# Moving the MoE token gather and its evacuation from a pre-loop prologue and pass tail to the top of each expert pass

A Trainium2 kernel in raw Bass, reviewed for correctness before it was run.

## The reference

~~~python
import jax, jax.numpy as jnp
from jax import lax
import numpy as np
D_MODEL = 1024
BATCH = 1
SEQ = 256
DEPTH = 2
CHUNK = 64
N_META = 16
POOL_WINDOWS = (2, 4, 8, 16)
N_POOL_GROUPS = len(POOL_WINDOWS)
POOL_GROUP = D_MODEL // N_POOL_GROUPS
CONV_WIDTH = 3
D_FF = 7 * D_MODEL // 2
N_EXPERTS = 8
TOP_K = 2
EPS = 1e-6
N_POOL_LAYERS = (DEPTH + 1) // 2
N_CONV_LAYERS = DEPTH // 2
kernel_name = "hybrid_pool_shortconv_moe_encoder"
def rms_norm(x, g):
    xf = x.astype(jnp.float32)
    y = xf * lax.rsqrt(jnp.mean(xf * xf, axis=-1, keepdims=True) + EPS)
    return (y * g.astype(jnp.float32)).astype(x.dtype)
def pool_mixer(h, w_grp, scale):
    T = h.shape[1]
    hf = h.astype(jnp.float32)
    cs = jnp.cumsum(hf, axis=1)
    pos = jnp.arange(1, T + 1, dtype=jnp.float32)[:, None]
    outs = []
    for g, w in enumerate(POOL_WINDOWS):
        sl = slice(g * POOL_GROUP, (g + 1) * POOL_GROUP)
        c = cs[..., sl]
        lower = jnp.pad(c, ((0, 0), (w, 0), (0, 0)))[:, :T]
        mean = (c - lower) / jnp.minimum(pos, float(w))
        d = (mean - hf[..., sl]).astype(h.dtype)
        outs.append(jnp.einsum('btc,cd->btd', d, w_grp[g]))
    return jnp.concatenate(outs, axis=-1) * scale
def conv_mixer(h, w_in, conv_k, w_out):
    bcv = jnp.einsum('btd,de->bte', h, w_in)
    b, c, v = jnp.split(bcv, 3, axis=-1)
    u = c * v
    y = lax.conv_general_dilated(
        u, conv_k[:, None, :], window_strides=(1,), padding=[(CONV_WIDTH - 1, 0)],
        dimension_numbers=('NWC', 'WIO', 'NWC'), feature_group_count=u.shape[-1])
    return jnp.einsum('btd,de->bte', b * y, w_out)
def swiglu(h, w_gate, w_up, w_down):
    a = jnp.einsum('btd,df->btf', h, w_gate)
    u = jnp.einsum('btd,df->btf', h, w_up)
    return jnp.einsum('btf,fd->btd', jax.nn.silu(a) * u, w_down)
def moe_swiglu(h, router, w_gate, w_up, w_down):
    logits = jnp.einsum('btd,de->bte', h, router).astype(jnp.float32)
    top_v, top_i = lax.top_k(logits, TOP_K)
    top_w = jax.nn.softmax(top_v, axis=-1)
    gates = jnp.sum(jax.nn.one_hot(top_i, N_EXPERTS, dtype=jnp.float32) * top_w[..., None], axis=-2)
    gates = gates.astype(h.dtype)
    out = jnp.zeros_like(h)
    for e in range(N_EXPERTS):
        out = out + gates[..., e:e + 1] * swiglu(h, w_gate[e], w_up[e], w_down[e])
    return out
def setup_inputs(seed: int = 0) -> dict:
    key = jax.random.key(seed)
    ks = jax.random.split(key, 20)
    D, F, E, G, Dg = D_MODEL, D_FF, N_EXPERTS, N_POOL_GROUPS, POOL_GROUP
    Lp, Lc = N_POOL_LAYERS, N_CONV_LAYERS
    nrm = lambda k, s, sc: jax.random.normal(k, s, jnp.float32) * sc
    gain = lambda k, s: 1.0 + 0.05 * jax.random.normal(k, s, jnp.float32)
    return {
        "x": nrm(ks[0], (BATCH, SEQ, D), 1.0),
        "meta_tokens": nrm(ks[1], (N_META, D), 1.0),
        "pool_norm": gain(ks[2], (Lp, D)),
        "pool_w": nrm(ks[3], (Lp, G, Dg, Dg), Dg ** -0.5),
        "pool_scale": gain(ks[4], (Lp, D)),
        "dense_norm": gain(ks[5], (Lp, D)),
        "dense_w_gate": nrm(ks[6], (Lp, D, F), D ** -0.5),
        "dense_w_up": nrm(ks[7], (Lp, D, F), D ** -0.5),
        "dense_w_down": nrm(ks[8], (Lp, F, D), F ** -0.5),
        "conv_norm": gain(ks[9], (Lc, D)),
        "conv_w_in": nrm(ks[10], (Lc, D, 3 * D), D ** -0.5),
        "conv_kernel": nrm(ks[11], (Lc, CONV_WIDTH, D), CONV_WIDTH ** -0.5),
        "conv_w_out": nrm(ks[12], (Lc, D, D), D ** -0.5),
        "moe_norm": gain(ks[13], (Lc, D)),
        "moe_router": nrm(ks[14], (Lc, D, E), D ** -0.5),
        "moe_w_gate": nrm(ks[15], (Lc, E, D, F), D ** -0.5),
        "moe_w_up": nrm(ks[16], (Lc, E, D, F), D ** -0.5),
        "moe_w_down": nrm(ks[17], (Lc, E, F, D), F ** -0.5),
        "final_norm": gain(ks[18], (D,)),
    }
def reference(x, meta_tokens, pool_norm, pool_w, pool_scale, dense_norm, dense_w_gate, dense_w_up,
              dense_w_down, conv_norm, conv_w_in, conv_kernel, conv_w_out, moe_norm, moe_router,
              moe_w_gate, moe_w_up, moe_w_down, final_norm):
    B = x.shape[0]
    meta = jnp.broadcast_to(meta_tokens[None].astype(x.dtype), (B, N_META, x.shape[-1]))
    h = jnp.concatenate([meta, x], axis=1)
    for i in range(DEPTH):
        j = i // 2
        if i % 2 == 0:
            h = h + pool_mixer(rms_norm(h, pool_norm[j]), pool_w[j], pool_scale[j])
            h = h + swiglu(rms_norm(h, dense_norm[j]), dense_w_gate[j], dense_w_up[j], dense_w_down[j])
        else:
            h = h + conv_mixer(rms_norm(h, conv_norm[j]), conv_w_in[j], conv_kernel[j], conv_w_out[j])
            h = h + moe_swiglu(rms_norm(h, moe_norm[j]), moe_router[j], moe_w_gate[j], moe_w_up[j],
                               moe_w_down[j])
    out = rms_norm(h, final_norm)
    return out[:, N_META:]
_drawn_inputs = setup_inputs
def setup_inputs(seed=0):
    import zlib
    import numpy as np
    out = dict(_drawn_inputs(seed))
    spreads = {}
    factors = {}
    for name, (base, spread) in spreads.items():
        noise = np.random.default_rng([zlib.crc32(name.encode()), seed]).standard_normal(out[name].shape)
        drawn = base * np.exp(spread * noise) if base else spread * noise
        out[name] = __import__('jax').numpy.asarray(drawn.astype(out[name].dtype))
    for name, factor in factors.items():
        out[name] = (out[name] * factor).astype(out[name].dtype)
    return out
~~~

## The kernel before

This version passed the check below.

Parts that the change does not touch are left out, as marked.

~~~python
from contextlib import ExitStack
import concourse.bass as bass
from concourse import mybir
ACT = mybir.ActivationFunctionType
ALU = mybir.AluOpType
AX_X = mybir.AxisListType.X
F32 = mybir.dt.float32
F32R = mybir.dt.float32r
I32 = mybir.dt.int32
U32 = mybir.dt.uint32
P = 128
def build_encoder(nc, x, meta_tokens, pool_norm, pool_w, pool_scale, dense_norm, dense_w_gate,
                  dense_w_up, dense_w_down, conv_norm, conv_w_in, conv_kernel, conv_w_out,
                  moe_norm, moe_router, moe_w_gate, moe_w_up, moe_w_down, final_norm, out):
    SEQ, D = x.shape[1], x.shape[2]
    N_META = meta_tokens.shape[0]
    T = SEQ + N_META
    F = dense_w_gate.shape[2]
    E = moe_router.shape[2]
    TAPS = conv_kernel.shape[1]
    GROUPS, GW = pool_w.shape[1], pool_w.shape[2]
    WINDOWS = (2, 4, 8, 16)
    EPS = 1e-6
    KD = D // P
    KF = F // P
    NS = SEQ + TAPS - 1
    OLD = T - NS
    TT = SEQ // P
    STEPS = F // 512
    assert (KD, TT, GW, GROUPS, E, KF, STEPS, TAPS) == (8, 2, 256, 4, 8, 28, 7, 3)
    RING = 7
    GRAN, SUB = 2048, 1024
    G_GU = 1
    G_DN = G_GU + 2 * KF // 2
    G_CI = G_DN + KF // 2
    G_CO = G_CI + 3 * D // 256
    G_MOE = G_CO + D // 256
    PASS_G = 6 * STEPS
    PASS_S = 2 * PASS_G
    Q_MOE = 2 * G_MOE
    LEAD = 4
    M_LEAD = 6
    N_BANDS = 3 * len(WINDOWS) + 6
    BEHIND = 5
    assert PASS_S % RING == 0 and KF % RING == 0
    SPARE = 3
    ring_order = [(G_MOE + i) % RING for i in range(RING)]
# ... lines 48 to 51 left out
    def expert_granule(q):
        ahead, r = divmod(q - 2 * G_MOE, PASS_S)
        return r // 2, ahead
    with ExitStack() as ctx:
        def sem(name):
            return ctx.enter_context(nc.semaphore(name))
# ... lines 58 to 65 left out
        A_RAW, A_HI, A_LO = region(RING * GRAN * 4), region(RING * SUB * 4), region(RING * SUB * 4)
        A_AH, A_AL = region(KF * NS * 4), region(KF * NS * 4)
        A_NH, A_NL = region(KD * NS * 4), region(KD * NS * 4)
        A_XN, A_X = region(KD * T * 4), region(KD * T * 4)
# ... lines 70 to 74 left out
        X = place("X", A_X, [P, KD, T], F32)
# ... lines 76 to 84 left out
        band = place("band", A_AH, [P, len(WINDOWS) + 1, T], F32)
        hn_hi = place("hn_hi", A_AH, [P, TT, D], F32R)
        hn_lo = place("hn_lo", A_AL, [P, TT, D], F32R)
        xg_hi = place("xg_hi", A_AH + 8192, [P, KD, P], F32R)
        xg_lo = place("xg_lo", A_AL + 8192, [P, KD, P], F32R)
# ... lines 90 to 125 left out
        ps = ctx.enter_context(nc.psum_tensor("ps", [P, 8, 512], F32))
        TURNS = ((0, 0), (1, 0), (0, 1), (1, 1))
        RT_BANK, HT_BANK = (0, 1, 4, 5), (2, 3, 0, 1)
        PN, PS, DN, CN, MN, CK = 0, KD, 2 * KD, 3 * KD, 4 * KD, 5 * KD
# ... lines 130 to 145 left out
        arena_zero, rT_ready, racc_done, hnT_ready, hn_hi_done, hn_lo_done = (
            sem("arena_zero"), sem("rT_ready"), sem("racc_done"), sem("hnT_ready"), sem("hn_hi_done"), sem("hn_lo_done"))
        xg_done, lg_ready, mask_done, pos_ready, dlog, elog, route_done = (
            sem("xg_done"), sem("lg_ready"), sem("mask_done"), sem("pos_ready"), sem("dlog"),
            sem("elog"), sem("route_done"))
        t_ready, gath_ready, comb_ready, pt_ready = (
            sem("t_ready"), sem("gath_ready"),
            sem("comb_ready"), sem("pt_ready"))
        silu_done, mul_done, mTh_done, mTl_done, yh_done, yl_done = (
            sem("silu_done"), sem("mul_done"), sem("mTh_done"), sem("mTl_done"), sem("yh_done"), sem("yl_done"))
        xgh_done, xgl_done, pT_done, gs_done, pick_done, comb_added = (
            sem("xgh_done"), sem("xgl_done"), sem("pT_done"), sem("gs_done"), sem("pick_done"), sem("comb_added"))
        rn_done, gates_done, count_ready = sem("rn_done"), sem("gates_done"), sem("count_ready")
        ss_fin, rt_fin, o_done = sem("ss_fin"), sem("rt_fin"), sem("o_done")
# ... lines 160 to 174 left out
        def turn_after(s):
            return 12 * s + 11 if s < STEPS - 1 else PASS_S - 5
        block = ctx.enter_context(nc.Block())
        @block.sync
        def _(sp):
# ... lines 180 to 182 left out
            sp.dma_start(tok[0:T - 2 * P, 2, :], x[0, 2 * P - N_META:SEQ, :]).then_inc(tok_in[2], 16)
            def load(g, turns, src, dst_pat, **sizes):
                if g >= RING or not isinstance(turns, int):
                    sp.wait_ge(lo_done, 2 * (g - RING) + 2 + 2 * RING * turns)
                fill(g % RING, src, dst_pat, **sizes)
            def fill(slot, src, dst_pat, **sizes):
                sp.dma_start(raw[slot][:, :].rearrange(dst_pat, **sizes), src).then_inc(raw_full[slot], 16)
            def slot_free(j, t):
                slot = expert_slot[j]
                before_j = [i for i in range(j) if expert_slot[i] == slot]
                if before_j:
                    sp.wait_ge(lo_done, Q_MOE + 2 * before_j[-1] + 2 + PASS_S * t)
                elif not isinstance(t, int):
                    last = [i for i in range(PASS_G) if expert_slot[i] == slot][-1]
                    sp.wait_ge(lo_done, Q_MOE + 2 * last + 2 - PASS_S + PASS_S * t)
                elif slot < RING:
                    sp.wait_ge(lo_done, 2 * (G_MOE + j - RING) + 2)
# ... lines 200 to 253 left out
            expert(0)
            sp.wait_ge(route_done, 1)
            n_pass = sp.value_load(npass[0:1, 0:1], min_val=E, max_val=2 * E)
            with sp.Fori(1, n_pass) as t:
# ... lines 258 to 266 left out
        def _(pool):
# ... lines 268 to 285 left out
            for i, w in enumerate(windows):
                banded(pool.memset(band[:, i, :], 1.0 / w))
            assert WINDOWS[-1] == OLD + 2 and WINDOWS[-2] <= OLD
            pool.wait_ge(bands, made[0])
            banded(pool.memset(band[:, wide, OLD:OLD + 1], 1.0 / (OLD + 1)))
# ... lines 291 to 310 left out
        def _(act):
            act.sem_inc(silu_done, 1)
            act.sem_inc(pT_done, 1)
            prm_src = [(pool_norm, 1), (pool_scale, 1), (dense_norm, 1), (conv_norm, 1), (moe_norm, 1)]
            row = 0
            for src, _ in prm_src:
                act.dma_start(param_rows[row:row + KD, :], src[0].rearrange("(c p) -> c p", p=P)).then_inc(prm_in, 16)
                row += KD
            act.dma_start(param_rows[row:row + TAPS * KD, :],
# ... lines 320 to 399 left out
            while q < Q_MOE:
                hi(q)
                q += 1
            def residual_out(i):
                tt, h = TURNS[i]
                act.wait_ge(rT_ready, i + 1)
                nc.scalar.activation(racc[:, tt, 512 * h:512 * h + 512], ps[:, RT_BANK[i], :],
                                     ACT.Copy).then_inc(racc_done, 1)
            for i in range(KD // 2):
                for c in (2 * i, 2 * i + 1):
                    act.wait_ge(x_new, 2 * KD + c + 1)
                    nc.scalar.activation(xn_sq[:, c, :], X[:, c, N_META:T], ACT.Square).then_inc(sq_done, 1)
                if i < M_LEAD // 2:
                    hi(q)
                    hi(q + 1)
                    q += 2
            residual_out(0)
            residual_out(1)
            act.wait_ge(ss_ready, 3)
            nc.scalar.activation(rstd, ps[:, 7, 0:TT], ACT.Sqrt, bias=eps, scale=1.0 / D).then_inc(rt_done, 1)
            act.wait_ge(rn_done, 1)
            for i, (tt, h) in enumerate(TURNS):
                act.wait_ge(hnT_ready, i + 1)
                nc.scalar.activation(hn_hi[:, tt, 512 * h:512 * h + 512], ps[:, HT_BANK[i], :],
                                     ACT.Copy, scale=rstd[:, tt:tt + 1]).then_inc(hn_hi_done, 1)
            residual_out(2)
            residual_out(3)
            act.wait_ge(dlog, 1)
            nc.scalar.activation(gw[:, 1, :], gw[:, 0, :], ACT.Exp).then_inc(elog, 1)
            nc.scalar.activation(warm[:, 0:1], eps, ACT.Silu)
            act.wait_ge(hnT_ready, 2 * TT)
            act.dma_start(gfin[:, :], final_norm.rearrange("(a d) -> a d", a=1).to_broadcast([P, D])).then_inc(gfin_in, 16)
            def gathered(t):
                act.wait_ge(gath_ready, 3 * t + 1)
                nc.scalar.activation(xg_hi[:, :, :], ps[:, 6:8, :], ACT.Copy).then_inc(xgh_done, 1)
            def y_high(t):
                act.wait_ge(sub_done, Q_MOE + PASS_S * (t + 1))
                act.wait_ge(gs_done, 1 + t + 1)
                for h in range(2):
                    nc.scalar.activation(y_hi[:, 512 * h:512 * h + 512], ps[:, 4 + h, :], ACT.Copy,
                                         scale=slot_gate).then_inc(yh_done, 1)
            gathered(0)
            act.wait_ge(route_done, 1)
            n_pass = act.value_load(npass[0:1, 0:1], min_val=E, max_val=2 * E)
            with act.Fori(0, n_pass) as t:
                turns = t * (PASS_S // (2 * RING))
                for r in range(M_LEAD, PASS_S + M_LEAD):
                    for s in range(STEPS):
                        if r == up_step(s) + 4 + BEHIND:
                            act.wait_ge(sub_done, Q_MOE + PASS_S * t + up_step(s) + 4)
                            act.wait_ge(mul_done, 1 + STEPS * t + s)
                            nc.scalar.activation(silu_m[:, :], ps[:, 0, :], ACT.Silu).then_inc(silu_done, 1)
                        if r == turn_after(s) + 1 + (BEHIND if s < STEPS - 1 else 3):
                            act.wait_ge(t_ready, STEPS * t + s + 1)
                            nc.scalar.activation(mT_hi[:, :, :], ps[:, 2, :], ACT.Copy).then_inc(mTh_done, 1)
                    if r == up_end(2) + 1 + BEHIND:
                        act.wait_ge(pt_ready, t + 1)
                        nc.scalar.activation(pickT[:, :, :], ps[:, 3, 0:TT * P], ACT.Copy).then_inc(pT_done, 1)
                    if r == PASS_S + 3:
                        gathered(t + 1)
                    if r == PASS_S + 4:
                        y_high(t)
                    hi(Q_MOE + r, turns, t)
            nc.scalar.activation(warm[:, 1:2], eps, ACT.Sqrt)
            for tt in range(TT):
                act.wait_ge(comb_added, TT * n_pass + tt + 1)
                nc.scalar.activation(junk[:, :], racc[:, tt, :], ACT.Square, accum_out=ssum[:, tt:tt + 1]).then_inc(ss_fin, 1)
                act.wait_ge(ss_fin, tt + 1)
                nc.scalar.activation(rstd[:, tt:tt + 1], ssum[:, tt:tt + 1], ACT.Sqrt, bias=eps,
                                     scale=1.0 / D).then_inc(rt_fin, 1)
        @block.vector
        def _(dve):
            dve.sem_inc(dmul, 1)
            dve.sem_inc(dhid_lo, 1)
            dve.sem_inc(mul_done, 1)
            dve.sem_inc(gs_done, 1)
            dve.sem_inc(yl_done, 2)
            steps = [0]
            def link(ins):
                steps[0] += 1
                ins.then_inc(dve_step, 1)
                dve.wait_ge(dve_step, steps[0])
            def lo(q, turns=0):
                dve.wait_ge(hi_done, q + 1 + 2 * RING * turns)
                nc.vector.tensor_tensor(w_lo[:, q % RING, :],
                                        raw_sub(q),
                                        w_hi[:, q % RING, :].bitcast(F32), ALU.subtract).then_inc(lo_done, 1)
            def residual_lo(nn, c):
                gain = (DN, CN)[nn - 1]
                dve.wait_ge(nh_done, KD * nn + c + 1)
                nc.vector.scalar_tensor_tensor(out=n_lo[:, c, :], in0=X[:, c, OLD:T], scalar=prm[:, gain + c:gain + c + 1],
                                               in1=n_hi[:, c, :].bitcast(F32), op0=ALU.mult,
                                               op1=ALU.subtract).then_inc(nl_done, 1)
            def inverse(nn):
                dve.wait_ge(rt_done, nn)
                nc.vector.reciprocal(rs[:, :, :], rs[:, :, :]).then_inc(rs_done, 1)
                dve.wait_ge(rs_done, nn)
            dve.wait_ge(trt_done, 1)
            nc.vector.reciprocal(tss, tss).then_inc(trs_done, 1)
            dve.wait_ge(trs_done, 1)
            nc.vector.tensor_scalar(tok_n[:, 1, :], tok[:, 1, :], tss[:, 1:2], None, ALU.mult).then_inc(tn_dve, 1)
            R = T - 2 * P
# ... lines 502 to 611 left out
            for c in range(KD):
# ... lines 613 to 619 left out
                nc.vector.tensor_scalar(xg32[:, c, :], X[:, c, N_META:T], prm[:, MN + c:MN + c + 1], None,
                                        ALU.mult).then_inc(xg_done, 1)
                if c % 2 and c < M_LEAD:
                    lo(Q_MOE + c - 1)
                    lo(Q_MOE + c)
# ... lines 625 to 643 left out
            def normed_lo(i):
                tt, h = TURNS[i]
                at_ = slice(512 * h, 512 * h + 512)
                dve.wait_ge(hn_hi_done, i + 1)
                nc.vector.scalar_tensor_tensor(out=hn_lo[:, tt, at_], in0=ps[:, HT_BANK[i], :],
                                               scalar=rstd[:, tt:tt + 1], in1=hn_hi[:, tt, at_].bitcast(F32),
                                               op0=ALU.mult, op1=ALU.subtract).then_inc(hn_lo_done, 1)
            normed_lo(0)
# ... lines 652 to 654 left out
                                                scalar=1.0, in1=mask[:, :, :], op0=ALU.add, op1=ALU.mult))
            nc.vector.tensor_scalar(slot_of[:, :, E:2 * E], rank[:, :, :], -1.0 - P, None, ALU.add)
            link(nc.vector.tensor_scalar(slot_of[:, :, 0:E], rank[:, :, :], -1.0, None, ALU.add))
            def make_pick(t):
                for tt in range(TT):
                    ins = nc.vector.tensor_scalar(pick[:, tt, :], iota[:, :], slot_of[:, tt, bass.ds(t, 1)], None,
                                                  ALU.is_equal)
                ins.then_inc(pick_done, 1)
            make_pick(0)
            dve.wait_ge(count_ready, 1)
            link(nc.vector.tensor_reduce(cmax, ps[:, 7, 0:E], AX_X, ALU.max))
            link(nc.vector.tensor_scalar(cmax, cmax, float(P), float(E), ALU.is_gt, ALU.mult))
            nc.vector.tensor_scalar(npass[:, :], cmax, float(E), None, ALU.add).then_inc(route_done, 1)
            for i in range(1, 2 * TT):
                normed_lo(i)
            dve.wait_ge(elog, 1)
            link(nc.vector.tensor_scalar(gw[:, 2, :], gw[:, 1, :], 1.0, None, ALU.add))
            link(nc.vector.reciprocal(gw[:, 2, :], gw[:, 2, :]))
            link(nc.vector.tensor_tensor(gw[:, 3, :], gw[:, 1, :], gw[:, 2, :], ALU.mult))
            for tt in range(TT):
                link(nc.vector.tensor_scalar(gates[:, tt, :], oh1[:, tt, :], gw[:, 2, tt:tt + 1], None, ALU.mult))
                nc.vector.scalar_tensor_tensor(out=gates[:, tt, :], in0=oh2[:, tt, :], scalar=gw[:, 3, tt:tt + 1],
                                               in1=gates[:, tt, :], op0=ALU.mult, op1=ALU.add).then_inc(gates_done, 1)
            def gathered(t):
                for h, bank in enumerate((0, 3)):
                    dve.wait_ge(gath_ready, 3 * t + 2 + h)
                    nc.vector.tensor_copy(xg_lo[:, 4 * h:4 * h + 4, :],
                                          ps[:, bank, :].rearrange("p (k t) -> p k t", k=4)).then_inc(xgl_done, 1)
            def y_low(t):
                for h in range(2):
                    at_ = slice(512 * h, 512 * h + 512)
                    dve.wait_ge(yh_done, 2 * t + h + 1)
                    nc.vector.scalar_tensor_tensor(out=y_lo[:, at_], in0=ps[:, 4 + h, :], scalar=slot_gate,
                                                   in1=y_hi[:, at_].bitcast(F32), op0=ALU.mult,
                                                   op1=ALU.subtract).then_inc(yl_done, 1)
            def combined(t):
                for tt in range(TT):
                    b = (6, 2)[tt]
                    dve.wait_ge(comb_ready, TT * t + tt + 1)
                    nc.vector.tensor_tensor(racc[:, tt, :], ps[:, b:b + 2, :].rearrange("p a n -> p (a n)"),
                                            racc[:, tt, :], ALU.add).then_inc(comb_added, 1)
            gathered(0)
            dve.wait_ge(route_done, 1)
            n_pass = dve.value_load(npass[0:1, 0:1], min_val=E, max_val=2 * E)
            with dve.Fori(0, n_pass) as t:
                turns = t * (PASS_S // (2 * RING))
                for r in range(M_LEAD, PASS_S + M_LEAD):
                    if r == 11:
                        combined(t)
                    for s in range(STEPS):
                        if r == up_end(s) + BEHIND:
                            dve.wait_ge(silu_done, 1 + STEPS * t + s + 1)
                            dve.wait_ge(sub_done, Q_MOE + PASS_S * t + up_end(s) + 1)
                            nc.vector.tensor_tensor(hid_m[:, :], silu_m[:, :], ps[:, 1, :], ALU.mult).then_inc(mul_done, 1)
                        if r == turn_after(s) + (BEHIND if s < STEPS - 1 else 3):
                            dve.wait_ge(mTh_done, STEPS * t + s + 1)
                            nc.vector.tensor_tensor(mT_lo[:, :, :], ps[:, 2, :].rearrange("p (k t) -> p k t", k=4),
                                                    mT_hi[:, :, :].bitcast(F32), ALU.subtract).then_inc(mTl_done, 1)
                    if r == up_end(2) + BEHIND:
                        dve.wait_ge(pT_done, 1 + t + 1)
                        nc.vector.tensor_copy(slot_gate, ps[:, 3, TT * P:TT * P + 1]).then_inc(gs_done, 1)
                        make_pick(t + 1)
                    if r == PASS_S + 2:
                        gathered(t + 1)
                    if r == PASS_S + 4:
                        y_low(t)
                    lo(Q_MOE + r, turns)
            combined(n_pass)
            dve.wait_ge(gfin_in, 16)
            for tt in range(TT):
                dve.wait_ge(rt_fin, tt + 1)
                link(nc.vector.reciprocal(rstd[:, tt:tt + 1], rstd[:, tt:tt + 1]))
                nc.vector.scalar_tensor_tensor(out=racc[:, tt, :], in0=racc[:, tt, :], scalar=rstd[:, tt:tt + 1],
                                               in1=gfin[:, :], op0=ALU.mult, op1=ALU.mult).then_inc(o_done, 1)
        @block.tensor
        def _(pe):
            mm = nc.tensor.matmul
            def use(q, turns=0):
                pe.wait_ge(lo_done, q + 1 + 2 * RING * turns)
            def features(bank, n, sub_col, q, mov_hi, mov_lo, first, last):
                wh = w_hi[:, q % RING, sub_col:sub_col + P]
                wl = w_lo[:, q % RING, sub_col:sub_col + P]
                mm(ps[:, bank, 0:n], wh, mov_hi, start=first, stop=False)
                mm(ps[:, bank, 0:n], wh, mov_lo, start=False, stop=False)
                return mm(ps[:, bank, 0:n], wl, mov_hi, start=False, stop=last)
            def mean_square(nn, bank):
                for c in range(KD):
                    pe.wait_ge(sq_done, KD * (nn - 1) + c + 1)
                    last = mm(ps[:, bank, 0:NS], ones[:, :], xn[:, c * T:c * T + NS], start=(c == 0), stop=(c == KD - 1))
                last.then_inc(ss_ready, 1)
            pe.wait_ge(consts, 8)
            for a in range(2):
                pe.wait_ge(tok_in[a], 32 if a == 0 else 16)
                for h in range(2):
                    for k in range(4):
                        c = 4 * h + k
                        last = nc.tensor.transpose(ps[:, 2 * a + h, k * P:(k + 1) * P], tok[:, a, c * P:(c + 1) * P], ident[:, :])
                    last.then_inc(xT_ready, 1)
            R = T - 2 * P
            pe.wait_ge(tok_in[2], 16)
            for c in range(KD):
                last = nc.tensor.transpose(ps[:, 4, c * R:(c + 1) * R], tok[0:R, 2, c * P:(c + 1) * P], ident[0:R, 0:R])
            last.then_inc(xT_ready, 1)
            pe.wait_ge(prm_in, 16 * 6)
            nc.tensor.transpose(ps[:, 6, 0:64], param_rows[:, :], ident[0:64, 0:64]).then_inc(xT_ready, 1)
# ... lines 760 to 783 left out
            with pe.Fori(0, 2) as it:
                for n in range(STEPS):
# ... lines 786 to 790 left out
                    for part in range(2):
                        for s in range(2):
                            use(q, 2 * it)
                            for m in range(2):
                                for k in range(4):
                                    c = 4 * s + k
                                    if n == 0 and part == 0:
                                        pe.wait_ge(nl_done, KD + c + 1)
                                    last = features(b + 2 * part + m, NS, k * 256 + m * P, q, n_hi[:, c, :], n_lo[:, c, :],
# ... lines 800 to 803 left out
            for half in range(2):
                pe.wait_ge(dmul, 1 + 2 * STEPS - 1 + half)
                for i in range(2 * STEPS):
# ... lines 807 to 809 left out
                    for c in range(4):
                        for k in range(2):
                            f = 2 * i + k
                            last = features((4 * half + c + 4) % 8, NS, k * 512 + c * P, q, hid_hi[:, f, :], hid_lo[:, f, :],
                                            f == 0, f == KF - 1)
                        if i == 2 * STEPS - 1 and c < 3:
                            last.then_inc(dn_ready, 1)
                    last.then_inc(sub_done, 1)
# ... lines 818 to 820 left out
            for j in range(KD // 2):
                for part in range(3):
                    for s in range(2):
                        use(q)
                        if j and s == 0:
                            pe.wait_ge((c_taken, u_made, z_made)[part], j)
                        for m in range(2):
                            for k in range(4):
                                c = 4 * s + k
                                if j == 0 and part == 0 and m == 0:
                                    pe.wait_ge(nl_done, 2 * KD + c + 1)
                                last = features(2 * part + m, NS, k * 256 + m * P, q, n_hi[:, c, :], n_lo[:, c, :],
# ... lines 833 to 835 left out
            def statistics(pair):
                for c in (2 * pair, 2 * pair + 1):
                    pe.wait_ge(sq_done, 2 * KD + max(c, 1) + 1)
                    for tt in range(TT):
                        last = mm(ps[:, 7, tt:tt + 1], xn_sq[:, c, tt * P:(tt + 1) * P], ones[:, 0:1],
                                  start=(c == 0 and tt == 0), stop=(c == KD - 1), skip_group_check=True)
                if pair == KD // 2 - 1:
                    last.then_inc(ss_ready, 1)
                for c in (2 * pair, 2 * pair + 1):
                    pe.wait_ge(xg_done, c + 1)
                    for tt in range(TT):
                        last = mm(ps[:, 6, tt * E:(tt + 1) * E], xg32[:, c, tt * P:(tt + 1) * P], r32[:, c, :],
                                  start=(c == 0 and tt == 0), stop=(c == KD - 1), skip_group_check=True)
                if pair == KD // 2 - 1:
                    last.then_inc(lg_ready, 1)
            def turn(src, first, i, banks, ready):
                tt, h = TURNS[i]
                for k in range(4):
                    col = first + tt * P
                    last = nc.tensor.transpose(ps[:, banks[i], k * P:(k + 1) * P], src[:, 4 * h + k, col:col + P], ident[:, :])
                last.then_inc(ready, 1)
            for i in range(KD // 2):
                if i == 1:
                    pe.wait_ge(z_made, KD // 2)
                for s in range(2):
                    use(q)
                    for m in range(2):
                        for k in range(4):
                            c = 4 * s + k
                            if i == 0 and m == 0:
                                pe.wait_ge(z_lo_done, c // 2 + 1)
                            last = features((2 * i + m + 6) % 8, SEQ, k * 256 + m * P, q, hid_hi[:, c, 0:SEQ],
                                            hid_lo[:, c, 0:SEQ], c == 0, c == KD - 1)
                        if s == 1 and m == 0:
                            last.then_inc(co_ready, 1)
                    last.then_inc(sub_done, 1)
                    q += 1
                    if i and s == (i < 3):
                        if i == 1:
                            pe.wait_ge(rout_in, 16)
                        statistics(i - 1)
                        if i == 2:
                            turn(X, N_META, 0, RT_BANK, rT_ready)
                            turn(X, N_META, 1, RT_BANK, rT_ready)
            for i in range(2 * TT):
                if i == 2:
                    statistics(KD // 2 - 1)
                if i >= 2:
                    pe.wait_ge(racc_done, i - 1)
                turn(xg32, 0, i, HT_BANK, hnT_ready)
            turn(X, N_META, 2, RT_BANK, rT_ready)
            turn(X, N_META, 3, RT_BANK, rT_ready)
            pe.wait_ge(mask_done, 1)
            for tt in range(TT):
                o = ps[:, 6, 32 + tt * E:32 + (tt + 1) * E]
                for s in range(tt):
                    mm(o, ones[:, :], mask[:, s, :], start=(s == 0), stop=False)
                last = mm(o, before[:, :], mask[:, tt, :], start=(tt == 0), stop=True)
            last.then_inc(pos_ready, 1)
            for tt in range(TT):
                last = mm(ps[:, 7, 0:E], ones[:, :], mask[:, tt, :], start=(tt == 0), stop=(tt == TT - 1))
            last.then_inc(count_ready, 1)
            def gather(t):
                for src, banks in ((hn_hi, (6, 7)), (hn_lo, (0, 3))):
                    if src is hn_lo and isinstance(t, int):
                        pe.wait_ge(hn_lo_done, 2 * TT)
                    for c in range(KD):
                        if src is hn_hi and c == KD // 2 and isinstance(t, int):
                            pe.wait_ge(route_done, 1)
                        for tt in range(TT):
                            last = mm(ps[:, banks[c // 4], (c % 4) * P:(c % 4 + 1) * P], src[:, tt, c * P:(c + 1) * P],
                                      pick[:, tt, :], start=(tt == 0), stop=(tt == TT - 1))
                        if c == KD - 1 or (src is hn_lo and c == KD // 2 - 1):
                            last.then_inc(gath_ready, 1)
            def combine(t):
                pe.wait_ge(pT_done, 1 + t)
                for h in range(2):
                    pe.wait_ge(yl_done, 2 * t + h + 1)
                    for tt in range(TT):
                        o = ps[:, (6, 2)[tt] + h, :]
                        mm(o, pickT[:, tt, :], y_hi[:, 512 * h:512 * h + 512], start=True, stop=False)
                        last = mm(o, pickT[:, tt, :], y_lo[:, 512 * h:512 * h + 512], start=False, stop=True)
                        if h == 1:
                            last.then_inc(comb_ready, 1)
            def stream(bank, q, turns, piece, k, tok_hi, tok_lo, first, last_one):
                o = ps[:, bank, :]
                wh = w_hi[:, q % RING, piece * 512:piece * 512 + 512]
                wl = w_lo[:, q % RING, piece * 512:piece * 512 + 512]
                mm(o, tok_hi, wh, start=first, stop=False)
                mm(o, tok_hi, wl, start=False, stop=False)
                return mm(o, tok_lo, wh, start=False, stop=last_one)
            pe.wait_ge(pick_done, 1)
            pe.wait_ge(hn_hi_done, 2 * TT)
            gather(0)
            pe.wait_ge(arena_zero, 3)
            pe.wait_ge(racc_done, 4)
            n_pass = pe.value_load(npass[0:1, 0:1], min_val=E, max_val=2 * E)
            with pe.Fori(0, n_pass) as t:
                turns = t * (PASS_S // (2 * RING))
                r = 0
                def up_like(bank):
                    nonlocal r
                    for i in range(4):
                        q = Q_MOE + r
                        use(q, turns)
                        if r == 2:
                            pe.wait_ge(xgl_done, 2 * t + 2)
                        for k in range(2):
                            c = 2 * i + k
                            last = stream(bank, q, turns, k, k, xg_hi[:, c, :], xg_lo[:, c, :], c == 0, c == KD - 1)
                        last.then_inc(sub_done, 1)
                        r += 1
                def turn_hidden(s):
                    pe.wait_ge(mul_done, 1 + STEPS * t + s + 1)
                    if s == 0:
                        pe.wait_ge(comb_added, TT * t + TT)
                    for k in range(4):
                        last = nc.tensor.transpose(ps[:, 2, k * P:(k + 1) * P], hid_m[:, k * P:(k + 1) * P], ident[:, :])
                    last.then_inc(t_ready, 1)
                def down(s):
                    nonlocal r
                    pe.wait_ge(mTl_done, STEPS * t + s + 1)
                    for k in range(4):
                        q = Q_MOE + r
                        use(q, turns)
                        for h in range(2):
                            last = stream(4 + h, q, turns, h, k, mT_hi[:, k, :], mT_lo[:, k, :], s == 0 and k == 0,
                                          s == STEPS - 1 and k == 3)
                        last.then_inc(sub_done, 1)
                        r += 1
                for s in range(STEPS):
                    if s == 0:
                        pe.wait_ge(xgh_done, t + 1)
                        pe.wait_ge(xgl_done, 2 * t + 1)
                    pe.wait_ge(silu_done, 1 + STEPS * t + s)
                    up_like(0)
                    if s >= 1:
                        turn_hidden(s - 1)
                    pe.wait_ge(mul_done, 1 + STEPS * t + s)
                    up_like(1)
                    if s == 0:
                        combine(t)
                    if s == 2:
                        pe.wait_ge(comb_added, TT * t + TT)
                        pe.wait_ge(gates_done, TT)
                        for tt in range(TT):
                            nc.tensor.transpose(ps[:, 3, tt * P:(tt + 1) * P], pick[:, tt, :].bitcast(F32), ident[:, :])
                        for tt in range(TT):
                            last = mm(ps[:, 3, TT * P:TT * P + 1], pick[:, tt, :].bitcast(F32),
                                      gates[:, tt, bass.ds(t % E, 1)], start=(tt == 0), stop=(tt == TT - 1))
                        last.then_inc(pt_ready, 1)
                    if s >= 1:
                        down(s - 1)
                pe.wait_ge(pick_done, t + 2)
                pe.wait_ge(pT_done, 1 + t + 1)
                pe.wait_ge(gs_done, 1 + t + 1)
                pe.wait_ge(silu_done, 1 + STEPS * t + STEPS)
                turn_hidden(STEPS - 1)
                gather(t + 1)
                down(STEPS - 1)
            combine(n_pass)
_INS = ["x", "meta_tokens", "pool_norm", "pool_w", "pool_scale", "dense_norm", "dense_w_gate", "dense_w_up",
        "dense_w_down", "conv_norm", "conv_w_in", "conv_kernel", "conv_w_out", "moe_norm", "moe_router",
        "moe_w_gate", "moe_w_up", "moe_w_down", "final_norm"]
def kernel(**inputs):
    import numpy as np
    import concourse.bacc as bacc
    from concourse import mybir as mb
    from concourse.bass_utils import run_bass_kernel_spmd
    nc = bacc.Bacc("TRN2", target_bir_lowering=False, num_devices=1)
    arrays, args = {}, []
    for name in _INS:
        a = np.ascontiguousarray(inputs[name])
        arrays[name] = a
        args.append(nc.dram_tensor(name, a.shape, mb.dt.from_np(a.dtype), kind="ExternalInput").ap())
    o = nc.dram_tensor("out", arrays["x"].shape, mb.dt.from_np(arrays["x"].dtype), kind="ExternalOutput").ap()
    build_encoder(nc, *args, o)
    r = run_bass_kernel_spmd(nc, [arrays], core_ids=[0])
    return r.results[0]["out"]
~~~

## The change

Each pass of the MoE loop needs its tokens gathered by `gather(t)` on the tensor engine and split by `gathered(t)` on the scalar and vector engines. The earlier version ran the first gather before the loop and prefetched the next pass's gather at the end of each trip. This version puts one gather and one evacuation at the head of every trip, with waits on `pick_done`, `pT_done`, `gs_done` and `silu_done` expressed in `t`. That removes the special first case and the unused gather after the last pass.

~~~diff
--- before.py
+++ after.py
@@ -437,13 +437,13 @@
                 act.wait_ge(gs_done, 1 + t + 1)
                 for h in range(2):
                     nc.scalar.activation(y_hi[:, 512 * h:512 * h + 512], ps[:, 4 + h, :], ACT.Copy,
                                          scale=slot_gate).then_inc(yh_done, 1)
-            gathered(0)
             act.wait_ge(route_done, 1)
             n_pass = act.value_load(npass[0:1, 0:1], min_val=E, max_val=2 * E)
             with act.Fori(0, n_pass) as t:
                 turns = t * (PASS_S // (2 * RING))
+                gathered(t)
                 for r in range(M_LEAD, PASS_S + M_LEAD):
                     for s in range(STEPS):
                         if r == up_step(s) + 4 + BEHIND:
                             act.wait_ge(sub_done, Q_MOE + PASS_S * t + up_step(s) + 4)
@@ -454,10 +454,8 @@
                             nc.scalar.activation(mT_hi[:, :, :], ps[:, 2, :], ACT.Copy).then_inc(mTh_done, 1)
                     if r == up_end(2) + 1 + BEHIND:
                         act.wait_ge(pt_ready, t + 1)
                         nc.scalar.activation(pickT[:, :, :], ps[:, 3, 0:TT * P], ACT.Copy).then_inc(pT_done, 1)
-                    if r == PASS_S + 3:
-                        gathered(t + 1)
                     if r == PASS_S + 4:
                         y_high(t)
                     hi(Q_MOE + r, turns, t)
             nc.scalar.activation(warm[:, 1:2], eps, ACT.Sqrt)
@@ -692,13 +690,13 @@
                     b = (6, 2)[tt]
                     dve.wait_ge(comb_ready, TT * t + tt + 1)
                     nc.vector.tensor_tensor(racc[:, tt, :], ps[:, b:b + 2, :].rearrange("p a n -> p (a n)"),
                                             racc[:, tt, :], ALU.add).then_inc(comb_added, 1)
-            gathered(0)
             dve.wait_ge(route_done, 1)
             n_pass = dve.value_load(npass[0:1, 0:1], min_val=E, max_val=2 * E)
             with dve.Fori(0, n_pass) as t:
                 turns = t * (PASS_S // (2 * RING))
+                gathered(t)
                 for r in range(M_LEAD, PASS_S + M_LEAD):
                     if r == 11:
                         combined(t)
                     for s in range(STEPS):
@@ -713,10 +711,8 @@
                     if r == up_end(2) + BEHIND:
                         dve.wait_ge(pT_done, 1 + t + 1)
                         nc.vector.tensor_copy(slot_gate, ps[:, 3, TT * P:TT * P + 1]).then_inc(gs_done, 1)
                         make_pick(t + 1)
-                    if r == PASS_S + 2:
-                        gathered(t + 1)
                     if r == PASS_S + 4:
                         y_low(t)
                     lo(Q_MOE + r, turns)
             combined(n_pass)
@@ -896,13 +892,11 @@
                 last = mm(ps[:, 7, 0:E], ones[:, :], mask[:, tt, :], start=(tt == 0), stop=(tt == TT - 1))
             last.then_inc(count_ready, 1)
             def gather(t):
                 for src, banks in ((hn_hi, (6, 7)), (hn_lo, (0, 3))):
-                    if src is hn_lo and isinstance(t, int):
+                    if src is hn_lo:
                         pe.wait_ge(hn_lo_done, 2 * TT)
                     for c in range(KD):
-                        if src is hn_hi and c == KD // 2 and isinstance(t, int):
-                            pe.wait_ge(route_done, 1)
                         for tt in range(TT):
                             last = mm(ps[:, banks[c // 4], (c % 4) * P:(c % 4 + 1) * P], src[:, tt, c * P:(c + 1) * P],
                                       pick[:, tt, :], start=(tt == 0), stop=(tt == TT - 1))
                         if c == KD - 1 or (src is hn_lo and c == KD // 2 - 1):
@@ -923,17 +917,20 @@
                 wl = w_lo[:, q % RING, piece * 512:piece * 512 + 512]
                 mm(o, tok_hi, wh, start=first, stop=False)
                 mm(o, tok_hi, wl, start=False, stop=False)
                 return mm(o, tok_lo, wh, start=False, stop=last_one)
-            pe.wait_ge(pick_done, 1)
             pe.wait_ge(hn_hi_done, 2 * TT)
-            gather(0)
             pe.wait_ge(arena_zero, 3)
             pe.wait_ge(racc_done, 4)
             n_pass = pe.value_load(npass[0:1, 0:1], min_val=E, max_val=2 * E)
             with pe.Fori(0, n_pass) as t:
                 turns = t * (PASS_S // (2 * RING))
                 r = 0
+                pe.wait_ge(pick_done, t + 1)
+                pe.wait_ge(pT_done, 1 + t)
+                pe.wait_ge(gs_done, 1 + t)
+                pe.wait_ge(silu_done, 1 + STEPS * t)
+                gather(t)
                 def up_like(bank):
                     nonlocal r
                     for i in range(4):
                         q = Q_MOE + r
@@ -985,14 +982,9 @@
                                       gates[:, tt, bass.ds(t % E, 1)], start=(tt == 0), stop=(tt == TT - 1))
                         last.then_inc(pt_ready, 1)
                     if s >= 1:
                         down(s - 1)
-                pe.wait_ge(pick_done, t + 2)
-                pe.wait_ge(pT_done, 1 + t + 1)
-                pe.wait_ge(gs_done, 1 + t + 1)
-                pe.wait_ge(silu_done, 1 + STEPS * t + STEPS)
                 turn_hidden(STEPS - 1)
-                gather(t + 1)
                 down(STEPS - 1)
             combine(n_pass)
 _INS = ["x", "meta_tokens", "pool_norm", "pool_w", "pool_scale", "dense_norm", "dense_w_gate", "dense_w_up",
         "dense_w_down", "conv_norm", "conv_w_in", "conv_kernel", "conv_w_out", "moe_norm", "moe_router",
~~~

## The check

The check is the build for the chip, then a run in the instruction-level simulator with its race detector on. The run must end, and the outputs must be finite and agree with the reference within bounds. The ways it can end:

A. it passes
B. a data race: two accesses to the same memory (SBUF, PSUM or DRAM) that nothing orders, a PSUM bank conflict among them
C. a semaphore race: a wait that different increments can meet, or an increment or clear that is not ordered with a wait and can change what the wait sees
D. deadlock or hang: instructions wait on each other for ever, whether the build finds the cycle, the simulator stops, or the run times out
E. NaN or inf turns up in an output or on the way
F. wrong values: finite, but they differ from the reference by more than the check allows
G. a read of memory that was never written or still holds another tile's data, or an access out of bounds
H. the build refuses the kernel: no space, an operand or instruction that the hardware rules do not allow, or a check of the builder such as low-precision accumulation
I. the chip stops the program with an error

## The review, before the run

**Entry to the loop on PE: `npass`.** DVE writes it last in its routing chain: `nc.vector.tensor_scalar(npass[:, :], cmax, float(E), None, ALU.add).then_inc(route_done, 1)`. SP, ACT and DVE each issue `wait_ge(route_done, 1)` before `value_load`.

PE's only such wait was inside `gather(0)`, under `c == KD // 2 and isinstance(t, int)`, and the edit deletes it. PE now runs `wait_ge(hn_hi_done, 2 * TT)`, `wait_ge(arena_zero, 3)`, `wait_ge(racc_done, 4)` and then `pe.value_load(npass[0:1, 0:1], ...)`.

Could one of those three imply `route_done`?
- `hn_hi_done` reaches 4 from ACT after `rn_done` and `hnT_ready`.
- `racc_done` reaches 4 from ACT after `rT_ready`, which PE raises before the count matmuls.
- The producer of `arena_zero` is not shown, but the name points to initial zeroing. Nothing shown places it after the `npass` write.

So the read is unordered against the write. It is probably early too. Once PE has issued the count matmuls, DVE still has the rank, two `slot_of` writes, two pick writes, a reduce and two scalar ops, four of them linked. The four hi copies and two residual copies on ACT may already be done. PE could then load an unwritten or stale trip count.

**PSUM bank 7, trip 0.** The count matmuls write `ps[:, 7, 0:E]`, and DVE reads it with `tensor_reduce(cmax, ps[:, 7, 0:E], AX_X, ALU.max)`. `gather(0)` writes banks 6 and 7, reaching bank 7 at `c == 4`, after 8 matmuls into bank 6.

The new wait is `pick_done >= t + 1`, which is 1 at t = 0. `make_pick(0)` gives that increment before DVE issues the reduce. The deleted `route_done` wait stood exactly at `c == KD // 2` to cover this read. Without it, a PE write and a DVE read of one bank are unordered. The Trainium skill's "PSUM — Partial Sum Buffer" says such an overlap raises a collision error and can return wrong data.

**Other banks.**
- Bank 6 in trip 0: the positions are consumed before the pick is written, so `pick_done` covers it.
- Bank 0: `silu_done >= 1 + STEPS * t` covers all seven Silu reads of the previous trip.
- Bank 3: `pT_done` and `gs_done >= 1 + t` cover the transpose copy and gate copy of the previous trip. At t = 0 the initial `sem_inc` gives 1.
- Banks 0 and 3 in trip 0: `hn_lo_done >= 4` and `racc_done >= 4` cover the earlier reads.
- Banks 6 and 7 in later trips: `turn_hidden(0)` already waited `comb_added >= TT * t + TT`.

**Counts.** `gath_ready` rises 3 per trip; ACT waits 3t+1 and DVE 3t+2 and 3t+3. `xgh_done` rises 1 and `xgl_done` 2, matching PE's t+1, 2t+1 and 2t+2. Dropping the final gather removes producer and consumers together.

**Buffer reuse.** `xg_hi` is rewritten at the next trip's head, after `y_high` waited `sub_done >= Q_MOE + PASS_S * (t + 1)`, so all its readers are finished. `xg_lo` follows `y_low`, which waits on `yh_done`. The pick for trip t+1 is written after `pT_done`, following its transpose and gate use.

**Deadlock.** `down(6)` needs weight splits only through r = PASS_S - 1. The lead splits through PASS_S + 5 need the slot of PASS_S - 2, which `down(6)` releases. The pick for the next trip is made mid-pass. No cycle appears with a correct trip count; a garbage one could hang PE.

**Numerics and shapes.** Operands, dtypes and accumulation flags are unchanged.

**Least trusted place:** PE's `value_load(npass)` without `route_done`, then bank 7 in the first gather. Both are unordered accesses that a race detector should report. The main rival outcome is the early load being rejected first as an unwritten or out-of-range value.

A 5%, B 69%, C 2%, D 6%, E 1%, F 3%, G 9%, H 1%, I 4%.
Forecast: B.

## The result

The version read memory that it had not written, or went out of bounds.

~~~text
RuntimeError: Attempt to read data for sbuf tensor npass_108 (id: 65) accessed memory that's uninitialized
~~~

## The repair

A later version passed the same check. Against the failing version:

~~~diff
--- before.py
+++ after.py
@@ -915,18 +915,19 @@
                 o = ps[:, bank, :]
                 wh = w_hi[:, q % RING, piece * 512:piece * 512 + 512]
                 wl = w_lo[:, q % RING, piece * 512:piece * 512 + 512]
                 mm(o, tok_hi, wh, start=first, stop=False)
                 mm(o, tok_hi, wl, start=False, stop=False)
                 return mm(o, tok_lo, wh, start=False, stop=last_one)
             pe.wait_ge(hn_hi_done, 2 * TT)
             pe.wait_ge(arena_zero, 3)
             pe.wait_ge(racc_done, 4)
+            pe.wait_ge(route_done, 1)
             n_pass = pe.value_load(npass[0:1, 0:1], min_val=E, max_val=2 * E)
             with pe.Fori(0, n_pass) as t:
                 turns = t * (PASS_S // (2 * RING))
                 r = 0
                 pe.wait_ge(pick_done, t + 1)
                 pe.wait_ge(pT_done, 1 + t)
                 pe.wait_ge(gs_done, 1 + t)
                 pe.wait_ge(silu_done, 1 + STEPS * t)
                 gather(t)
~~~

## Why

**The fault.** PE reads its trip count with nothing ordering that read after the write.

The writer shown is DVE: `nc.vector.tensor_scalar(npass[:, :], cmax, float(E), None, ALU.add).then_inc(route_done, 1)`. SP, ACT and DVE each wait for `route_done` before `value_load`.

Before the edit PE did too, in a hidden place. `gather(0)` contained `pe.wait_ge(route_done, 1)`, guarded by `c == KD // 2 and isinstance(t, int)`. It stood ahead of `n_pass = pe.value_load(npass[0:1, 0:1], min_val=E, max_val=2 * E)`, so one wait guarded two things: bank 7 and the later load. The edit moved `gather` below the load and deleted that wait.

**Order of events.** PE issues the count matmuls and raises `count_ready`. It then needs only `hn_hi_done` at 2 * TT = 4, `arena_zero` at 3 and `racc_done` at 4.
- The four `hn_hi` copies and four `residual_out` copies are ACT work. ACT issues them all before `act.wait_ge(dlog, 1)`, and none waits for `route_done`.
- The producer of `arena_zero` is in lines left out. The failure shows that it did not hold PE back long enough.

After `make_pick(0)`, DVE must still pass `dve.wait_ge(count_ready, 1)`, run a linked `tensor_reduce`, run a linked `tensor_scalar`, and only then write `npass`. PE reached its load first and found bytes nobody had written: "sbuf tensor npass_108 (id: 65) accessed memory that's uninitialized".

The message names no engine. PE is identified by the edit, which took the wait from PE alone, and by the repair, which returns it to PE alone and passes.

**The repair.** Its one line, `pe.wait_ge(route_done, 1)` before the load, removes the fault. `route_done` rises when the `npass` write completes, so the read then follows the write. This is a cure: it supplies the missing order and does not merely pre-fill the tensor.

The same line closes a second gap. In the failing version PE would enter `gather(0)` on `pick_done` at 1, which `make_pick(0)` raises before DVE issues `tensor_reduce(cmax, ps[:, 7, 0:E], AX_X, ALU.max)`. Gather writes bank 7 from c = 4, after 4 * 2 = 8 matmuls into bank 6.

The reduce is linked ahead of the `npass` write, so waiting for `route_done` before the loop puts every gather write after that read. The bank-7 hazard lies behind the load in PE's program order, so it could not be the first failure on this path.

**Not involved.** The waits at the top of the trip, the moved `gathered(t)` calls and the now unconditional `hn_lo_done` wait are unchanged by the repair, and the repaired version passes with them.

**Not settled.** What the race detector would have said about `npass`, or about bank 7, had the uninitialised read not stopped the run, is not shown. A version with the wait only inside the loop's gather was not run.

## On a chip

Yes: by the code, nothing keeps PE from taking its trip count from whatever SBUF held before the write, and a count that differs from the other engines' would leave semaphore waits unmet; no chip run is shown. The bank-7 overlap, if the two accesses coincided, would be a hardware error and could return wrong data, by the Trainium skill's "PSUM — Partial Sum Buffer".

## The review in hindsight

The review named the cause. It traced the deleted `route_done` wait, checked that neither `hn_hi_done` nor `racc_done` could stand in for it, and wrote that PE "could then load an unwritten or stale trip count". It then chose another letter.

The step that went wrong is "Both are unordered accesses that a race detector should report." That assumed the missing order would be reported before the missing data. The review had already called the read "probably early too", and with no write to `npass` shown before the routing chain, an early read meets unwritten bytes and can fail at the read itself.

Its own count of DVE's remaining work after the count matmuls pointed that way: the two `cmax` instructions are linked, and the first cannot start until `count_ready`. The bank-7 race, its second support for B, sits after the load in PE's order and could not come first. The early read deserved more than 9%.

Its checks of counts, other banks, buffer reuse and deadlock agree with the repaired version passing.

## What to carry to other kernels

When code that contains a wait is moved or its special first case is removed, list everything later on that engine that relied on the wait, including register loads that mention no part of the moved code. Check that each engine that loads a shared trip count has a wait of its own, or on the writing engine an explicit drain, that orders the load after the write, directly or through another engine. When an unordered register load from SBUF is also likely to come before the only write, expect the simulator to stop on uninitialised memory, and rank faults by program order on the engine concerned.
